# A change to a kernel

A Trainium2 kernel in raw Bass. Each change is traced through the code before it is run; then its result is given, and at the end why.

## The inputs

From the reference program:

~~~python
D_MODEL = 1024
BATCH = 1
SEQ = 256
DEPTH = 2
HEAD_DIM = 64
ROPE_THETA = 10000.0
EPS = 1e-6
Q_BLOCK = 128
A_HEADS = 4
MOBA_BLOCK = 256
MOBA_TOPK = 3
B_HEADS = 8
B_KV_HEADS = 2
WINDOW = 128
C_HEADS = 4
C_HALF = HEAD_DIM // 2
N_BRANCH = 3
D_FF = 2816
CONV_W = 3
A_W = A_HEADS * HEAD_DIM
B_QW = B_HEADS * HEAD_DIM
B_KVW = B_KV_HEADS * HEAD_DIM
C_W = C_HEADS * HEAD_DIM
IN_SIZES = (A_W, A_W, A_W, B_QW, B_KVW, B_KVW, C_W, C_W, C_W, N_BRANCH * D_MODEL)
IN_COLS = sum(IN_SIZES)
SPLIT_POINTS = tuple(np.cumsum(IN_SIZES)[:-1].tolist())
DEPTH_2 = 4
N_MIXERS = 3
RET_HEADS = 4
RET_DK = D_MODEL // RET_HEADS
RET_DV = 2 * RET_DK
RET_CHUNK = 128
GN_EPS = 1e-5
LRU_WIDTH = (5 * D_MODEL) // 4
LRU_BLOCKS = 10
LRU_BLOCK_DIM = LRU_WIDTH // LRU_BLOCKS
CONV_WIDTH = 4
LRU_C = 8.0
MLA_HEADS = 8
MLA_NOPE = 128
MLA_ROPE = 64
MLA_V = 128
MLA_Q_RANK = 384
MLA_KV_RANK = 256
ATTN_BLOCK = 128
D_FF_2 = 4 * D_MODEL
ROPE_BASE = 10000.0
LN_EPS = 1e-5
RMS_EPS = 1e-6
def setup_inputs(seed=0):
    out = dict(first_inputs(seed))
    for name, value in second_inputs(seed + 1).items():
        if name != "x":
            out[name + "_2"] = value
    return out
def setup_inputs(seed=0):
    import zlib
    import numpy as np
    out = dict(_drawn_inputs(seed))
    spreads = {}
    factors = {'qn_a': 8.0,
     'kn_a': 8.0,
     'qn_b': 8.0,
     'kn_b': 8.0,
     'sinks': 7.847,
     'qn_c': 4.759,
     'kn_c': 4.295,
     'subln': 4.365,
     'mlp_norm': 3.463,
     'conv_b': 5.791,
     'ret_gn_g_2': 8.0,
     'lru_conv_b_2': 8.0,
     'lru_b_a_2': 8.0,
     'lru_b_x_2': 8.0,
     'mla_q_norm_2': 8.0,
     'mla_kv_norm_2': 8.0,
     'mla_w_uq_2': 3.663}
    for name, (base, spread) in spreads.items():
        noise = np.random.default_rng([zlib.crc32(name.encode()), seed]).standard_normal(out[name].shape)
        drawn = base * np.exp(spread * noise) if base else spread * noise
        out[name] = __import__('jax').numpy.asarray(drawn.astype(out[name].dtype))
    for name, factor in factors.items():
        out[name] = (out[name] * factor).astype(out[name].dtype)
    return out
~~~

## The kernel

This version passes the check below. Parts that the changes do not touch are left out, as marked.

~~~python
from contextlib import ExitStack
import numpy as np
import concourse.bass as bass
from concourse import mybir
ALU = mybir.AluOpType
ACT = mybir.ActivationFunctionType
F32 = mybir.dt.float32
F32R = mybir.dt.float32r
I32 = mybir.dt.int32
AX = mybir.AxisListType.X
P = 128
S = 256
TT = S // P
D = 1024
DT = D // P
DEPTH = 2
ROWS_DMAS = 5 * DEPTH
HD = 64
EPS = 1e-6
# ... lines 20 to 28 left out
FFT = FF // P
# ... lines 30 to 32 left out
MH, NOPE, ROPE, MV, QR, KVR = 8, 128, 64, 128, 384, 256
FF2 = 4096
NSLOT, SLOT = 5, 2048
AHEAD = 3
NBANK = 4
MAP = P + S
C_ID = 0
C_CAUSAL = C_ID + P
# ... lines 41 to 48 left out
PF_ATTN, PF_MLP, PF_CB, PF_CW = 0, 8, 16, 60
PF = 192
G_RET, G_LCW, G_LCB, G_BA, G_BX, G_LAM, G_QN, G_KN = 0, 32, 72, 82, 92, 102, 112, 115
G_ALL = 117
NORMS = 8
TAIL, HALVES = 3, 2
T_QA, T_KA, T_QB, T_KB, T_QC, T_KC, T_SUB = 0, 64, 128, 192, 256, 288, 320
# ... lines 56 to 60 left out
    causal = np.where(k <= q, 0.0, -1e30)
# ... lines 62 to 94 left out
        self.r, self.uses, self.fills, self.seq = r, uses, fills, seq
# ... lines 96 to 98 left out
        self.n, self.uses, self.fills = n, [0] * n, [0] * n
# ... lines 100 to 109 left out
def plan():
    slots, banks, tabs, his = Ring(NSLOT), Ring(NBANK), Ring(1), Ring(1)
    def rows(name, tt):
        for h in range(HALVES):
            banks.take(name, (tt, h))
            his.take(name, (tt, h))
    def bank(name, ns, hi=False):
        for n in ns:
            banks.take(name, n)
            if hi:
                his.take(name, n)
    def slot(name, ns, cols=SLOT, dmas=1):
        for n in ns:
            slots.take(name, n, weight=16 * dmas).cols = cols
# ... lines 124 to 249 left out
    for c in range(6, 10):
        slot("lw", [c])
        bank("lw", [c])
    for g in range(2):
        his.take("lru", g)
    slot("lwo", range(5))
    layer_norm(2)
# ... lines 257 to 288 stand in the diff
    layer_norm(5)
    retention(1)
    layer_norm(6)
    mlp(3)
    layer_norm(7)
    return slots, banks, tabs, his
def build(nc, I, out):
    slots, banks, tabs, his = plan()
    with ExitStack() as ctx:
# ... lines 298 to 302 left out
        wlo = [sb(f"slot_lo_{r}", SLOT, dt=F32R) for r in range(NSLOT)]
        whi = [sb(f"slot_hi_{r}", SLOT, dt=F32R) for r in range(NSLOT)]
        raw = [nc.alloc_sbuf_tensor_at(f"slot{r}", [P, SLOT], F32, offset=base + r * SLOT * 4) for r in range(NSLOT)]
# ... lines 306 to 311 left out
        parg = sb("parg", G_ALL)
# ... lines 313 to 317 left out
        arena = sb("arena", 17408)
        zeros = sb("zeros", 512, dt=mybir.dt.bfloat16)
        bank = [ctx.enter_context(nc.psum_tensor(f"bank{r}", [P, 512], F32)) for r in range(NBANK)]
        acc = ctx.enter_context(nc.psum_tensor("acc", [P, TT, D], F32))
        def area(at, *shape):
            n = int(np.prod(shape))
            a = arena[:, at:at + n]
            if len(shape) == 2:
                return a.rearrange("p (a b) -> p a b", b=shape[1])
            if len(shape) == 3:
                return a.rearrange("p (a b c) -> p a b c", b=shape[1], c=shape[2])
            return a
        ident = con[:, C_ID:C_ID + P]
        causal = con[:, C_CAUSAL:C_CAUSAL + MAP]
        band = con[:, C_BAND:C_BAND + MAP]
        cosr, sinr, cos4, sin4 = (trig[:, i, :] for i in range(4))
# ... lines 334 to 358 left out
        rg = area(10240, 16, S)
        rsd = area(14336, RH, MAP)
        lu, lr, li, la, lth, lgt = (area(i * 2560, LT, S) for i in range(6))
        lwa = area(15360, LT, P)
        lwx = tab[:, 0:LW].rearrange("p (n e) -> p n e", e=P)
        mc = area(0, TT, 640)
        mcn = area(1280, TT, 640)
# ... lines 366 to 372 stand in the diff
        mkn = area(11008, 8, S)
        mv = area(13056, TT, D)
        mtm = area(3072, 4, 512)
        y2 = xn
        def parts(i, at, j, jat, *shape):
            n = int(np.prod(shape))
            return [spl[k][:, c:c + n].rearrange("p (a b) -> p a b", b=shape[-1]) if len(shape) == 2 else
                    spl[k][:, c:c + n].rearrange("p (a b c) -> p a b c", b=shape[1], c=shape[2])
                    for k, c in ((i, at), (j, jat))]
        hT = parts(0, 0, 0, 2048, DT, S)
        yT1 = parts(1, 0, 1, 2048, DT, S)
        mrgs = parts(0, 0, 0, 2048, DT, S)
# ... lines 385 to 391 stand in the diff
        slot_full = [sem(f"slot_full{r}") for r in range(NSLOT)]
        slot_hi = [sem(f"slot_hi{r}") for r in range(NSLOT)]
        slot_lo = [sem(f"slot_lo{r}") for r in range(NSLOT)]
        slot_free = [sem(f"slot_free{r}") for r in range(NSLOT)]
        bank_full = [sem(f"bank_full{r}") for r in range(NBANK)]
        bank_read = [sem(f"bank_read{r}") for r in range(NBANK)]
# ... lines 398 to 403 left out
        V = {n: sem(n) for n in names}
        block = ctx.enter_context(nc.Block())
        def full(eng, u):
            eng.wait_ge(bank_full[u.r], u.uses + 1)
# ... lines 408 to 414 left out
            def ahead(self, u):
                self.upto(u.seq + AHEAD)
        def evacuated(eng, u):
            eng.wait_ge(bank_read[u.r], u.uses + 2)
        @block.sync
        def _(sp):
            def load(u, *moves):
                sp.wait_ge(slot_free[u.r], u.uses + 1)
                for dst, src in moves:
                    sp.dma_start(dst, src).then_inc(slot_full[u.r], 16)
            def columns(w, c, n=256, k=8):
# ... lines 426 to 431 stand in the diff
                    return (raw[r][:, :].rearrange("p (k n) -> p k n", n=D),
                            w[c:c + 2 * P, :].rearrange("(k p) n -> p k n", p=P))
                return at
            def put(u, what):
                load(u, what(u.r))
            def gain(half, name, L):
                sp.dma_start(tab[:, half * D:(half + 1) * D], I[name][L:L + 1].to_broadcast([P, D]))\
# ... lines 439 to 441 left out
            for L in range(DEPTH):
                def of(name):
                    return I[name][L]
                for i, c in enumerate((*CHUNKS, *range(9, 21))):
# ... lines 446 to 453 left out
                    if i == 5:
                        for at, n, name in ((T_QA, 64, "qn_a"), (T_KA, 64, "kn_a"), (T_QB, 64, "qn_b"), (T_KB, 64, "kn_b"),
# ... lines 456 to 458 left out
                            sp.dma_start(tokc[:, at:at + n], I[name][L:L + 1]
                                          .to_broadcast([P, n])).then_inc(V["tok_loaded"], 16)
# ... lines 461 to 502 left out
            def retention(n):
# ... lines 504 to 507 left out
                sp.wait_ge(V["tab_free"], u.uses + 1)
                sp.dma_start(tab[:, 0:RH * MAP], I["decay"]).then_inc(V["tab_full"], 16)
# ... lines 510 to 517 left out
            for c in range(5):
                put(slots["lw", c], columns(I["lru_w_in_2"][0], LW + c * 256))
                if c == 2:
                    sp.wait_ge(V["tab_free"], tabs["lg", 0].uses + 1)
# ... lines 522 to 526 left out
            for c in range(5):
                if c == 1:
                    layer_norm(2)
                put(slots["lwo", c], rows(I["lru_w_o_2"][0], c * 256))
            mlp(1)
            def part(u, per, at, w, c, n):
                k = w.shape[0] // P
# ... lines 534 to 542 stand in the diff
                c0, c1 = (2 * i) * (NOPE + ROPE), (2 * i + 1) * (NOPE + ROPE)
                load(u, part(u, 384, 0, w, c0, NOPE), part(u, 384, NOPE, w, c1, NOPE),
                     part(u, 384, 2 * NOPE, w, c0 + NOPE, ROPE), part(u, 384, 2 * NOPE + ROPE, w, c1 + NOPE, ROPE))
            for g in range(2):
                put(slots["mukv", g], columns(I["mla_w_ukv_2"][0], g * D, D, 2))
            for c in range(4):
                put(slots["mwo", c], rows(I["mla_w_o_2"][0], c * 256))
# ... lines 550 to 559 left out
        def _(pe):
            done = []
            def mm(o, w, m, start=True, stop=True, inc=None, transpose=False):
                if transpose:
                    i = nc.tensor.transpose(o, w, ident)
                else:
                    i = nc.tensor.matmul(o, w, m, start=start, stop=stop)
                if inc is not None:
                    i.then_inc(inc, 1)
                elif done:
                    i.then_inc(done.pop(0), 1)
            def product(o, ws, ms, start, stop, inc=None):
                for i, (a, b) in enumerate(((0, 0), (0, 1), (1, 0))):
                    mm(o, ws(a), ms(b), start and i == 0, stop and i == 2, inc if i == 2 else None)
            def freed(u):
                done.append(slot_free[u.r])
            def flush():
                while done:
                    pe.drain().then_inc(done.pop(0), 1)
            def wait(sem, value):
                flush()
                pe.wait_ge(sem, value)
            def arrived(u):
                pe.wait_ge(slot_lo[u.r], u.uses + 1)
# ... lines 584 to 587 left out
            def open_bank(u):
                pe.wait_ge(bank_read[u.r], u.uses + 1)
                return bank[u.r], bank_full[u.r]
            def token_rows(u, o, tt, end=None, fresh=()):
                w, n = wide(u.r), 256
                for k in range(DT):
                    if fresh and k % 4 == 0:
                        evacuated(pe, fresh[k // 4])
                    product(o[:, tt * n:(tt + 1) * n], lambda i: hT[i][:, k, tt * P:(tt + 1) * P],
                            lambda i: w[i][:, k, 0:n], k == 0, k == DT - 1, end if k == DT - 1 else None)
            def token_major(u, b):
                arrived(u)
                o, end = open_bank(b)
                for tt in range(TT):
                    token_rows(u, o, tt, end if tt == TT - 1 else None)
                freed(u)
            def rows_turned(name, src, tt, ready, count):
                flush()
                for h in range(HALVES):
                    pe.wait_ge(ready, count + HALVES * tt + h + 1)
                    o, end = open_bank(banks[name, (tt, h)])
                    for j in range(4):
# ... lines 610 to 616 stand in the diff
                        turned(1)
                    for i, (u, b) in enumerate(pairs):
                        if tt == 0:
                            arrived(u)
                            opened[i] = open_bank(b)
# ... lines 622 to 628 stand in the diff
                o, end = open_bank(b)
                for j in range(2):
                    for tt in range(TT):
                        mm(o[:, j * S + tt * P:j * S + (tt + 1) * P], back[:, i, tt, j * P:(j + 1) * P], None,
                           inc=end if (j, tt) == (1, 1) else None, transpose=True)
# ... lines 634 to 643 left out
            def transposes(b, src, f, nf=2):
                o, end = open_bank(b)
                for j in range(nf):
                    for tt in range(TT):
                        mm(o[:, j * S + tt * P:j * S + (tt + 1) * P], src[:, tt, (f + j) * P:(f + j + 1) * P], None,
                           inc=end if (j, tt) == (nf - 1, TT - 1) else None, transpose=True)
# ... lines 650 to 661 left out
            def tail(us, lhs, ready, turned):
                for tt in range(TT):
                    for i, u in enumerate(us):
                        last = i == TAIL - 1
# ... lines 666 to 672 left out
            def project(name, n, lhs, ready, turned):
                def of(c):
                    return lambda i: lhs[i][:, 2 * c:2 * c + 2, :]
                for c in range(n - TAIL):
                    ready(c)
                    accumulate(slots[name, c], of(c), c == 0)
                flush()
                tail([slots[name, c] for c in range(n - TAIL, n)], [of(c) for c in range(n - TAIL, n)],
                     lambda i: ready(n - TAIL + i), turned)
# ... lines 682 to 694 left out
            def in_sbuf(name, keys=range(4)):
                flush()
                for u in {banks[name, k].r: banks[name, k] for k in keys}.values():
                    evacuated(pe, u)
# ... lines 699 to 702 left out
            def softmax_scores(name, ms, pairs):
                for m in ms:
                    o, end = open_bank(banks[name, m])
                    ab = pairs(m)
                    for tt in range(TT):
                        c0, n = tt * P, (tt + 1) * P
                        for i, (q, k) in enumerate(ab):
                            mm(o[:, c0:c0 + n], q[:, tt * P:(tt + 1) * P], k[:, 0:n], i == 0, i == len(ab) - 1,
                               end if tt == 1 and i == len(ab) - 1 else None)
# ... lines 712 to 722 left out
            def ln_turned(n):
                return lambda tt: rows_turned(f"ln{n}", x, tt, V["ln_scaled"], 4 * n)
# ... lines 725 to 848 left out
            def retention(n):
# ... lines 850 to 860 left out
                wait(V["rot_out"], (8, 19)[n])
# ... lines 862 to 879 left out
                project(k + "wo", 8, ryT, lambda c: pe.wait_ge(V["ry_ready"], 8 * n + c + 1), ln_turned(6 if n else 0))
# ... lines 881 to 889 left out
            for f in range(LT):
                in_sbuf("lw", [f // 2])
                o, end = open_bank(banks["lg", f])
                mm(o[:, 0:S], lwa[:, f, :], lu[:, f, :])
                mm(o[:, S:2 * S], lwx[:, f, :], lu[:, f, :], inc=end)
            done.append(V["tab_free"])
            for c in range(6, 10):
# ... lines 897 to 970 stand in the diff
            flush()
        def col(a, n=1):
            return stat[:, a:a + n]
        def spread(a, *shape):
            n = len(shape)
            if n == 2:
                return a.rearrange("p (a o) -> p a o", o=1).to_broadcast([P, *shape])
# ... lines 978 to 983 left out
        BN, MV, LVAR, LSTD, LR = 444, 480, 488, 490, 492
        C_SSQ, C_VAR, C_STD, C_R = 496, 500, 504, 508
        PROD, JUNK, LSUM, LNEG, LSSQ = 512, 576, 820, 822, 824
        LEPS = 826
        SM = 580
        def sm(g, k, tt=None, j=None):
            a = SM + (g * 6 + k) * 8
            if tt is None:
                return col(a, 8)
            return col(a + tt * 4 + j) if j is not None else col(a + tt * 4, 4)
# ... lines 994 to 1007 left out
        def turned_heads(tts, c, nh, n, cc, ss, tm):
            v, o0, o1 = head_rows(qk, c, nh, n), head_rows(tm[0], 0, nh, n), head_rows(tm[1], 0, nh, n)
            def table(a, b, e):
                return con[:, a:a + TT * n].rearrange("p (t o n) -> p t o n", o=1, n=n)[:, :, :, b:e]\
                    .to_broadcast([P, TT, nh, e - b])
# ... lines 1013 to 1021 left out
        def _(act):
            A = nc.scalar.activation
            def copy(o, i, u, func=ACT.Copy, **kw):
                return A(o, i, func, **kw).then_inc(bank_read[u.r], 1)
# ... lines 1026 to 1078 left out
            def hi_part(name, k, o):
                u = banks[name, k]
                full(act, u)
                k = k if isinstance(k, int) else k[1]
                A(o[0][:, 2 * k:2 * k + 2, :], bank[u.r][:, :].rearrange("p (a s) -> p a s", s=S), ACT.Copy)\
                    .then_inc(V["hi_out"], 1)
# ... lines 1085 to 1115 left out
                def turned(js, g):
                    for i, j in enumerate(js):
                        u = banks[f"pt{L}", j]
                        full(act, u)
                        copy(pt1[:, g % 2, i, :], bank[u.r][:, 0:MAP], u)
# ... lines 1121 to 1182 left out
            def copies(name, k, dst, func=ACT.Copy):
                u = banks[name, k]
                full(act, u)
                copy(dst, bank[u.r][:, :].rearrange("p (a s) -> p a s", s=dst.shape[-1]), u, func=func)
# ... lines 1187 to 1212 left out
            def project(name, n):
                for c in range(n - 1):
                    weights.ahead(slots[name, c])
# ... lines 1216 to 1251 left out
            for c in range(5):
# ... lines 1253 to 1255 left out
                for j in range(2):
                    f = 2 * c + j
                    i = A(lu[:, f, :], bank[u.r][:, j * S:(j + 1) * S], ACT.Identity,
                          scale=parg[:, G_LCW + 30 + f:G_LCW + 31 + f], bias=parg[:, G_LCB + f:G_LCB + f + 1])
# ... lines 1260 to 1268 left out
            for g in range(2):
                fs = slice(5 * g, 5 * g + 5)
# ... lines 1271 to 1273 left out
                act.drain()
                A(lr[:, fs, :], la[:, fs, :], ACT.Square).then_inc(V["lru_exp"], 1)
                weights.ahead(slots["lw", 7 + g])
            for g in range(2):
                fs = slice(5 * g, 5 * g + 5)
                act.wait_ge(V["lru_ratio"], g + 1)
                A(lth[:, fs, :], lth[:, fs, :], ACT.Sqrt).then_inc(V["lru_root"], 1)
# ... lines 1281 to 1283 left out
            for g in range(2):
                fs = slice(5 * g, 5 * g + 5)
                act.wait_ge(V["lru_product"], g + 1)
                A(lyT[0][:, fs, :], lr[:, fs, :], ACT.Copy).then_inc(V["hi_out"], 1)
            project("lwo", 5)
            layer_norm(2)
            weights.ahead(slots["lwo", 4])
# ... lines 1291 to 1331 stand in the diff
            layer_norm(5)
            weights.ahead(slots["w2_2", 16])
            retention(1)
            layer_norm(6)
# ... lines 1336 to 1339 left out
        def _(dve):
            T, TS, TTO = nc.vector.tensor_copy, nc.vector.tensor_scalar, nc.vector.tensor_tensor
            STT, RED = nc.vector.scalar_tensor_tensor, nc.vector.tensor_reduce
            def d():
                dve.drain()
            def split(u):
                dve.wait_ge(slot_hi[u.r], u.uses + 1)
# ... lines 1347 to 1349 left out
            def lo_part(name, k, o):
                u = banks[name, k]
                dve.wait_ge(V["hi_out"], his[name, k].uses + 1)
                k = k if isinstance(k, int) else k[1]
                TTO(o[1][:, 2 * k:2 * k + 2, :], bank[u.r][:, :].rearrange("p (a s) -> p a s", s=S),
                    f32(o[0][:, 2 * k:2 * k + 2, :]), ALU.subtract).then_inc(bank_read[u.r], 1)
            nc.vector.memset(col(LEPS), LN_EPS)
            nc.vector.memset(zeros[:, :], 0.0).then_inc(V["zeroed"], 1)
            def params_out():
                u = banks["par", 0]
                full(dve, u)
                for i in range(DEPTH):
# ... lines 1362 to 1364 left out
                    last = T(par[:, i, 188:192], o[:, 60:64])
                last.then_inc(bank_read[u.r], 1)
            def lo_rows(name, tt):
                for h in range(HALVES):
                    u = banks[name, (tt, h)]
                    dve.wait_ge(V["hi_out"], his[name, (tt, h)].uses + 1)
                    o = [part[:, 4 * h:4 * h + 4, tt * P:(tt + 1) * P] for part in hT]
                    TTO(o[1], bank[u.r][:, :].rearrange("p (a s) -> p a s", s=P), f32(o[0]), ALU.subtract)\
                        .then_inc(bank_read[u.r], 1)
# ... lines 1374 to 1661 left out
            def copies(name, k, dst):
                u = banks[name, k]
                full(dve, u)
                T(dst, bank[u.r][:, :].rearrange("p (a s) -> p a s", s=dst.shape[-1])).then_inc(bank_read[u.r], 1)
# ... lines 1666 to 1698 left out
            def project(name, n):
                for c in range(n - 1):
                    weights.ahead(slots[name, c])
            def softplus():
                TS(col(SPZ, LT), parg[:, G_LAM:G_LAM + LT], -1.0, None, ALU.mult)
                d()
                TTO(col(SPA, LT), parg[:, G_LAM:G_LAM + LT], col(SPZ, LT), ALU.max).then_inc(V["softplus_in"], 1)
# ... lines 1706 to 1728 left out
            def rotated(u, c, s, first, n):
                full(dve, u)
                if n - first >= 2:
                    dve.wait_ge(V["rot_out"], n - 1)
                tm = rtm
                i = bank[u.r][:, :].rearrange("p (a s) -> p a s", s=S)
                for k, table in enumerate((c, s)):
# ... lines 1736 to 1755 stand in the diff
                    weights.ahead(slots[k + "w", c])
                if n == 0:
                    u = banks["par", 1]
                    full(dve, u)
                    T(parg[:, :], bank[u.r][:, 0:G_ALL]).then_inc(bank_read[u.r], 1)
# ... lines 1761 to 1770 left out
                for h in range(RH):
                    b = banks[k + "s", h]
                    full(dve, b)
                    TTO(rsd[:, h, :], bank[b.r][:, 0:MAP], tab[:, h * MAP:(h + 1) * MAP], ALU.mult)\
                        .then_inc(bank_read[b.r], 1)
                dve.drain().then_inc(V["tab_free"], 1)
                for h in range(RH):
                    weights.ahead(slots[k + "w", 16 + 2 * h])
                    us = [banks[k + "o", 2 * h + tt] for tt in range(TT)]
# ... lines 1780 to 1791 left out
                    for tt, u in enumerate(us):
                        TS(ro[:, tt, h * RDV:(h + 1) * RDV], bank[u.r][:, :], col(MV + 2 * tt), col(LR + tt),
                           ALU.subtract, ALU.mult).then_inc(bank_read[u.r], 1)
# ... lines 1795 to 1828 left out
            for c in range(5):
# ... lines 1830 to 1832 left out
                for sh in (1, 2, 3):
                    for j in range(2):
                        f = 2 * c + j
                        tap = G_LCW + 10 * (3 - sh) + f
                        last = STT(out=lu[:, f, sh:S], in0=bank[u.r][:, j * S:(j + 1) * S - sh],
# ... lines 1838 to 1840 left out
                last.then_inc(bank_read[u.r], 1)
            weights.ahead(slots["lw", 5])
            for g in range(2):
                fs = slice(5 * g, 5 * g + 5)
# ... lines 1845 to 1847 left out
                TTO(lr[:, fs, :], lr[:, fs, :], spread(col(SP + 5 * g, 5), 5, S), ALU.mult).then_inc(V["lru_nl"], 1)
            weights.ahead(slots["lw", 6])
            for g in range(2):
                fs = slice(5 * g, 5 * g + 5)
# ... lines 1852 to 1855 left out
            for g in range(2):
                fs = slice(5 * g, 5 * g + 5)
# ... lines 1858 to 1867 left out
            for g in range(2):
                fs = slice(5 * g, 5 * g + 5)
                TTO(lr[:, fs, :], lr[:, fs, :], lgt[:, fs, :], ALU.mult).then_inc(V["lru_product"], 1)
            for g in range(2):
                fs = slice(5 * g, 5 * g + 5)
                dve.wait_ge(V["hi_out"], his["lru", g].uses + 1)
                TTO(lyT[1][:, fs, :], lr[:, fs, :], f32(lyT[0][:, fs, :]), ALU.subtract).then_inc(V["lru_y"], 1)
                if g == 0:
                    weights.ahead(slots["lw", 9])
            project("lwo", 5)
            layer_norm(2)
            weights.ahead(slots["lwo", 4])
# ... lines 1880 to 1948 stand in the diff
            layer_norm(5)
            weights.ahead(slots["w2_2", 16])
            retention(1)
            layer_norm(6)
# ... lines 1953 to 1956 left out
        def _(pool):
            TTO, T, TS = nc.gpsimd.tensor_tensor, nc.gpsimd.tensor_copy, nc.gpsimd.tensor_scalar
            for L in range(DEPTH):
# ... lines 1960 to 1962 left out
                pool.drain()
                gained_heads(TTO, QC1, 32, ((T_QC, 8), (T_KC, 8)))
                pool.drain()
                turned_heads(TTO, QC1, 16, 32, C_CC32, C_SS32, tmc)
                pool.drain()
# ... lines 1968 to 1979 left out
            def rotate(u, n, tm, out1, out2):
# ... lines 1981 to 1983 left out
                TTO(out2, c[:, S:2 * S], s[:, 0:S], ALU.add).then_inc(V["rot_out"], 1)
# ... lines 1985 to 2011 left out
~~~

## The check

Each version is built for the chip and then run in the instruction-level simulator with its race detector on. The run must end, and the outputs must be finite and agree with the reference within bounds. A version can fail by a data race, a semaphore race, a deadlock, NaN or inf, wrong values, a read of memory that it has not written, or a refusal by the build. The simulator fills memory that was never written with NaN and refuses most reads of bytes that still belong to an earlier tile. The race detector takes semaphore waits and drains, with what follows from them, as order. Queue order serves between TensorE's matmuls and transposes, except in the row-tile case below; on another engine it does not order a compute instruction's write after an earlier compute instruction's read, whatever the distance. It also counts as data races, when nothing orders them, two engines on one PSUM bank and 32-partition quadrant, reads included; two matmuls from different row tiles of one tiling mode into one bank and quadrant; and two Pool instructions in which different Q7 cores both read or both write the same 16 partitions, the cores being counted from each operand's start partition. A wait on an engine's compute instruction covers its earlier compute instructions. Most reads of SBUF or PSUM bytes last written under another tensor's name are refused, padding included.

## Change 1, to the kernel above

~~~diff
--- before.py
+++ after.py
@@ -257,32 +257,32 @@
     mlp(1)
     layer_norm(3)
     rows("ln3", 0)
+    slot("mw", [0, 1])
+    bank("mw", [0])
+    rows("ln3", 1)
+    bank("mw", [1])
     slot("mw", [2], dmas=2)
-    slot("mw", [0])
-    bank("mw", [2, 0])
-    rows("ln3", 1)
+    bank("mw", [2])
+    bank("mc", [0, 1])
     bank("mk", [0])
-    slot("mw", [1])
-    bank("mw", [1])
-    bank("mc", range(3))
-    for f in range(3):
+    for f in range(5):
         his.take("mc", f)
     for i in range(4):
         slot("muq", [i], 3 * 2 * (NOPE + ROPE), dmas=4)
-        bank("mq", [i])
-        if i % 2 == 0:
-            bank("mq", [4 + i // 2])
-    slot("mukv", [0])
-    bank("mkv", [0, 1, 4, 6])
-    slot("mukv", [1])
-    bank("mkv", [2, 3, 5, 7])
-    bank("ms", range(4))
-    bank("ms", range(4, 8))
+        bank("mq", ([0, 4], [1], [2, 5], [3])[i])
+        if i == 0:
+            bank("mc", [2])
+    slot("mukv", range(2))
+    bank("mkv", range(4))
+    bank("ms", range(8))
+    bank("mkv", [4, 6])
     bank("mp", range(4))
     bank("my", range(2))
+    bank("mkv", [5, 7])
     bank("mp", range(4, 8))
+    bank("mt", range(2), True)
     bank("my", range(2, 4))
-    bank("mt", range(4), True)
+    bank("mt", range(2, 4), True)
     slot("mwo", range(4))
     layer_norm(4)
     mlp(2)
@@ -366,7 +366,6 @@
         sc2 = area(0, 2, 4, MAP)
         pt2 = area(3072, 2, 4, MAP)
         mcsq = area(15104, TT, 640)
-        mcg = area(6144, 5, S)
         mkp = area(7424, S)
         mqr = area(7936, 4, S)
         mqn = area(8960, 8, S)
@@ -385,7 +384,7 @@
         hid = parts(1, 0, 1, 1536, 3, 2, S)
         ryT = parts(0, 0, 1, 0, 16, S)
         lyT = parts(0, 0, 1, 0, LT, S)
-        mcT = parts(0, 0, 0, 2048, 5, S)
+        mcT = parts(1, 0, 1, 2048, 5, S)
         yT2 = parts(1, 0, 1, 2048, DT, S)
         def f32(a):
             return a.bitcast(F32)
@@ -426,6 +425,11 @@
                 def at(r):
                     return (raw[r][:, 0:k * n].rearrange("p (k n) -> p k n", n=n),
                             w[:, c:c + n].rearrange("(k p) n -> p k n", p=P))
+                return at
+            def half(w, c, i, n=512, to=0):
+                def at(r):
+                    return (raw[r][:, :].rearrange("p (k n) -> p k n", n=512)[:, :, to:to + n],
+                            w[i * 512:(i + 1) * 512, c:c + n].rearrange("(k p) n -> p k n", p=P))
                 return at
             def rows(w, c):
                 def at(r):
@@ -534,9 +538,9 @@
                 return (raw[u.r][:, 0:k * per].rearrange("p (k n) -> p k n", n=per)[:, :, at:at + n],
                         w[:, c:c + n].rearrange("(k p) n -> p k n", p=P))
             u, w = slots["mw", 2], I["mla_w_in_2"][0]
+            for i in range(2):
+                put(slots["mw", i], half(w, 0, i))
             load(u, part(u, 256, 0, w, QR + 128, 192), part(u, 256, 192, w, QR + KVR, ROPE))
-            for c in range(2):
-                put(slots["mw", c], columns(w, c * 256))
             layer_norm(4)
             for i in range(4):
                 u, w = slots["muq", i], I["mla_w_uq_2"][0]
@@ -610,7 +614,24 @@
                         f = 4 * h + j
                         mm(o[:, j * P:(j + 1) * P], src[:, tt, f * P:(f + 1) * P], None, inc=end if j == 3 else None,
                            transpose=True)
-            def head(name, turned, pairs, held=()):
+            def half_rows(u, o, tt, i, end=None):
+                w = [part[u.r][:, :].rearrange("p (k n) -> p k n", n=512) for part in (whi, wlo)]
+                for k in range(4):
+                    product(o[:, :], lambda a: hT[a][:, 4 * i + k, tt * P:(tt + 1) * P], lambda a: w[a][:, k, :],
+                            (i, k) == (0, 0), (i, k) == (1, 3), end if (i, k) == (1, 3) else None)
+            def wide_head(name, turned, us, bs):
+                for tt in range(TT):
+                    if tt:
+                        turned(1)
+                    o, end = open_bank(bs[tt])
+                    for i, u in enumerate(us):
+                        if tt == 0:
+                            arrived(u)
+                        evacuated(pe, banks[name, (tt, i)])
+                        half_rows(u, o, tt, i, end)
+                        if tt:
+                            freed(u)
+            def head(name, turned, pairs):
                 opened = {}
                 for tt in range(TT):
                     if tt:
@@ -622,7 +643,7 @@
                         o, end = opened[i]
                         token_rows(u, o, tt, end if tt else None,
                                    [banks[name, (tt, h)] for h in range(HALVES)] if i == 0 else ())
-                        if tt and u not in held:
+                        if tt:
                             freed(u)
             def turned_back(i, src, b):
                 evacuated(pe, src)
@@ -897,74 +918,115 @@
                 two_tiles(slots["lw", c], banks["lw", c])
             project("lwo", 5, lyT, lambda c: pe.wait_ge(V["lru_y"], 1 if c < 2 else 2), ln_turned(2))
             mlp(1, ln_turned(3))
+            wide_head("ln3", ln_turned(3), [slots["mw", i] for i in range(2)], [banks["mw", tt] for tt in range(TT)])
             u = slots["mw", 2]
-            head("ln3", ln_turned(3), [(slots["mw", c], banks["mw", c]) for c in (2, 0)], held=(u,))
+            arrived(u)
+            o, end = open_bank(banks["mw", 2])
+            for tt in range(TT):
+                token_rows(u, o, tt, end if tt else None)
+            def latents(fs, b):
+                o, end = open_bank(banks["mc", b])
+                for i, f in enumerate(fs):
+                    for tt in range(TT):
+                        mm(o[:, i * S + tt * P:i * S + (tt + 1) * P], mcn[:, tt, f * P:(f + 1) * P], None,
+                           inc=end if (f, tt) == (fs[-1], 1) else None, transpose=True)
+            wait(V["cn_ready"], 1)
+            latents((0, 1), 0)
+            latents((2,), 1)
             o, end = open_bank(banks["mk", 0])
             w = wide(u.r)
             for k in range(DT):
                 product(o[:, 0:S], lambda i: w[i][:, k, P:2 * P],
                         lambda i: hT[i][:, k, :], k == 0, k == DT - 1, end if k == DT - 1 else None)
             freed(u)
-            token_major(slots["mw", 1], banks["mw", 1])
-            wait(V["cn_ready"], 1)
-            for i in range(3):
-                transposes(banks["mc", i], mcn, 2 * i, 2 if i < 2 else 1)
             wait(V["mcT_ready"], 3)
             for i in range(4):
                 u = slots["muq", i]
                 arrived(u)
                 w = [part[u.r][:, 0:3 * 384].rearrange("p (k n) -> p k n", n=384) for part in (whi, wlo)]
-                o, end = open_bank(banks["mq", i])
-                for j in range(2):
+                def straight():
+                    o, end = open_bank(banks["mq", i])
+                    for j in range(2):
+                        for k in range(3):
+                            product(o[:, j * S:(j + 1) * S], lambda a: w[a][:, k, j * P:(j + 1) * P],
+                                    lambda a: mcT[a][:, k, :], k == 0, k == 2, end if (j, k) == (1, 2) else None)
+                def turning(o, end):
                     for k in range(3):
-                        product(o[:, j * S:(j + 1) * S], lambda a: w[a][:, k, j * P:(j + 1) * P],
-                                lambda a: mcT[a][:, k, :], k == 0, k == 2, end if (j, k) == (1, 2) else None)
+                        product(o[:, (i % 2) * S:(i % 2 + 1) * S],
+                                lambda a: w[a][:, k, 2 * NOPE:3 * NOPE],
+                                lambda a: mcT[a][:, k, :], k == 0, k == 2, end if (i % 2, k) == (1, 2) else None)
                 if i % 2 == 0:
-                    turned, turned_end = open_bank(banks["mq", 4 + i // 2])
-                for k in range(3):
-                    product(turned[:, (i % 2) * S:(i % 2 + 1) * S],
-                            lambda a: w[a][:, k, 2 * NOPE:3 * NOPE],
-                            lambda a: mcT[a][:, k, :], k == 0, k == 2, turned_end if (i % 2, k) == (1, 2) else None)
+                    straight()
+                    both = open_bank(banks["mq", 4 + i // 2])
+                    turning(*both)
+                else:
+                    turning(*both)
+                    straight()
                 freed(u)
+                if i == 0:
+                    wait(V["cn_ready"], 2)
+                    latents((3, 4), 2)
+            wait(V["mcT_ready"], 5)
+            def kv(g):
+                u = slots["mukv", g]
+                return u, [part[u.r][:, :].rearrange("p (k h n) -> p k h n", h=4, n=256) for part in (whi, wlo)]
             for g in range(2):
-                u = slots["mukv", g]
+                u, w = kv(g)
                 arrived(u)
-                w = [part[u.r][:, :].rearrange("p (k h n) -> p k h n", h=4, n=256) for part in (whi, wlo)]
                 for i in range(2):
                     o, end = open_bank(banks["mkv", 2 * g + i])
                     for j in range(2):
                         for k in range(2):
                             product(o[:, j * S:(j + 1) * S], lambda a: w[a][:, k, 2 * i + j, 0:P],
                                     lambda a: mcT[a][:, 3 + k, :], k == 0, k == 1, end if (j, k) == (1, 1) else None)
+            def mla_pairs(h):
+                p = 64 * (h % 2)
+                return [(mqn[:, h, :], mkn[:, h, :]), (mqr[p:p + 64, h // 2, :], mkp[p:p + 64, :])]
+            def mla_values(g):
+                u, w = kv(g)
                 for tt in range(TT):
                     o, end = open_bank(banks["mkv", 4 + 2 * tt + g])
                     for k in range(2):
                         product(o[:, :], lambda a: mcT[a][:, 3 + k, tt * P:(tt + 1) * P],
                                 lambda a: w[a][:, k, :, P:2 * P], k == 0, k == 1, end if k == 1 else None)
                 freed(u)
-            def mla_pairs(h):
-                p = 64 * (h % 2)
-                return [(mqn[:, h, :], mkn[:, h, :]), (mqr[p:p + 64, h // 2, :], mkp[p:p + 64, :])]
-            wait(V["rot_out"], 11)
-            in_sbuf("mq", range(4))
-            in_sbuf("mkv", range(8))
-            softmax_scores("ms", range(8), mla_pairs)
-            for g in range(2):
+            def mla_transposes(g):
                 wait(V["mla_probs"], g + 1)
                 for j in range(4):
                     prob_transposes("mp", banks["mp", 4 * g + j], sc2[:, g, j, :])
-                in_sbuf("mp", range(4 * g, 4 * g + 4))
-                for tt in range(TT):
-                    o, end = open_bank(banks["my", 2 * g + tt])
-                    for j in range(4):
-                        h = 4 * g + j
+            def mla_weighted(g):
+                opened = [open_bank(banks["my", 2 * g + tt]) for tt in range(TT)]
+                in_sbuf("mkv", [4 + g, 6 + g])
+                for j in range(4):
+                    h = 4 * g + j
+                    in_sbuf("mp", [h])
+                    for tt in range(TT):
+                        o, end = opened[tt]
                         weighted(o[:, j * P:(j + 1) * P], pt2[:, g, j, :],
                                  lambda k, h=h: mv[:, k, h * P:(h + 1) * P], tt, end if j == 3 else None)
-            in_sbuf("my")
-            for i in range(4):
-                transposes(banks["mt", i], y2, 2 * i)
-            in_sbuf("mt")
-            project("mwo", 4, yT2, lambda c: None, ln_turned(4))
+            def mla_turned(g):
+                in_sbuf("my", [2 * g, 2 * g + 1])
+                for i in (2 * g, 2 * g + 1):
+                    transposes(banks["mt", i], y2, 2 * i)
+            def mla_ready(c):
+                if c == 1:
+                    mla_turned(1)
+                in_sbuf("mt", [c])
+            wait(V["rot_out"], 10)
+            in_sbuf("mq", range(4))
+            in_sbuf("mkv", range(2))
+            softmax_scores("ms", range(4), mla_pairs)
+            wait(V["rot_out"], 11)
+            in_sbuf("mkv", range(2, 4))
+            softmax_scores("ms", range(4, 8), mla_pairs)
+            mla_values(0)
+            mla_transposes(0)
+            mla_weighted(0)
+            mla_values(1)
+            mla_transposes(1)
+            mla_turned(0)
+            mla_weighted(1)
+            project("mwo", 4, yT2, mla_ready, ln_turned(4))
             mlp(2, ln_turned(5))
             retention(1)
             mlp(3, lambda tt: None)
@@ -1291,41 +1353,70 @@
             mlp(1)
             layer_norm(3)
             weights.ahead(slots["w2_1", 16])
-            weights.ahead(slots["mw", 2])
+            weights.ahead(slots["mw", 0])
+            for tt in range(TT):
+                u = banks["mw", tt]
+                full(act, u)
+                copy(mc[:, tt, 0:512], bank[u.r][:, :], u)
+                evacuated(act, u)
+                last = A(mcsq[:, tt, 0:QR], mc[:, tt, 0:QR], ACT.Square, accum_out=col(C_SSQ + tt))
+            last.then_inc(V["ckv_squared"], 1)
+            act.wait_ge(V["ckv_var"], 1)
+            A(col(C_STD, 2), col(C_VAR, 2), ACT.Sqrt).then_inc(V["ckv_std"], 1)
+            weights.ahead(slots["mw", 1])
+            def latents(fs):
+                for f in fs:
+                    u = banks["mc", (0, 0, 1, 2, 2)[f]]
+                    full(act, u)
+                    j = (0, 1, 0, 0, 1)[f]
+                    A(mcT[0][:, f, :], bank[u.r][:, j * S:(j + 1) * S], ACT.Copy, scale=parg[:, G_QN + f:G_QN + f + 1])\
+                        .then_inc(V["hi_out"], 1)
+            latents(range(3))
             u = banks["mw", 2]
             full(act, u)
             copy(mc[:, :, 512:640], bank[u.r][:, :].rearrange("p (t n) -> p t n", t=TT)[:, :, 0:P], u)
-            for c in range(2):
-                weights.ahead(slots["mw", c])
-                copies("mw", c, mc[:, :, c * 256:(c + 1) * 256])
-            for c in range(3):
-                evacuated(act, banks["mw", c])
-            for i, (c0, n) in enumerate(((0, QR), (QR, KVR))):
-                for tt in range(TT):
-                    last = A(mcsq[:, tt, c0:c0 + n], mc[:, tt, c0:c0 + n], ACT.Square, accum_out=col(C_SSQ + 2 * i + tt))
+            evacuated(act, u)
+            for tt in range(TT):
+                last = A(mcsq[:, tt, QR:QR + KVR], mc[:, tt, QR:QR + KVR], ACT.Square, accum_out=col(C_SSQ + 2 + tt))
             last.then_inc(V["ckv_squared"], 1)
-            act.wait_ge(V["ckv_var"], 1)
-            A(col(C_STD, 4), col(C_VAR, 4), ACT.Sqrt).then_inc(V["ckv_std"], 1)
-            for f in range(3):
-                n = 2 if f < 2 else 1
-                evacuated(act, banks["mc", f])
-                A(mcT[0][:, 2 * f:2 * f + n, :], mcg[:, 2 * f:2 * f + n, :], ACT.Copy).then_inc(V["hi_out"], 1)
+            act.wait_ge(V["ckv_var"], 2)
+            A(col(C_STD + 2, 2), col(C_VAR + 2, 2), ACT.Sqrt).then_inc(V["ckv_std"], 1)
+            u = banks["mk", 0]
+            full(act, u)
+            copy(mkp[:, :], bank[u.r][:, 0:S], u)
+            weights.ahead(slots["mw", 2])
             for i in range(4):
-                weights.ahead(slots["muq", i])
+                if i % 2:
+                    copies("mq", 4 + i // 2, mqr[:, i - 1:i + 1, :])
                 copies("mq", i, mqn[:, 2 * i:2 * i + 2, :])
-            for g in range(2):
-                weights.ahead(slots["mukv", g])
-                for i in (2 * g, 2 * g + 1):
-                    copies("mkv", i, mkn[:, 2 * i:2 * i + 2, :])
-            for g in range(2):
+                if i == 0:
+                    latents((3, 4))
+                if i < 3:
+                    weights.ahead(slots["muq", i])
+            for i in range(4):
+                copies("mkv", i, mkn[:, 2 * i:2 * i + 2, :])
+            weights.ahead(slots["muq", 3])
+            def mla_exps(g):
                 exps("mla_max", "mla_probs", g, g + 1, (NOPE + ROPE) ** -0.5, sc2)
+            def values_out(g):
+                copies("mkv", 4 + g, mv[:, 0:1, g * 512:(g + 1) * 512])
+            mla_exps(0)
+            weights.ahead(slots["mukv", 0])
+            values_out(0)
+            mla_exps(1)
+            values_out(1)
             for j in range(4):
                 u = banks["mp", 4 + j]
                 full(act, u)
                 copy(pt2[:, 1, j, :], bank[u.r][:, 0:MAP], u)
-            for i in range(4):
+            for i in range(2):
                 hi_part("mt", i, yT2)
-            project("mwo", 4)
+            weights.ahead(slots["mukv", 1])
+            weights.ahead(slots["mwo", 0])
+            for i in range(2, 4):
+                hi_part("mt", i, yT2)
+            for c in range(1, 3):
+                weights.ahead(slots["mwo", c])
             layer_norm(4)
             weights.ahead(slots["mwo", 3])
             mlp(2)
@@ -1736,20 +1827,18 @@
                     last = TTO(tm[:, 2 * (n % 2) + k, :].rearrange("p (a s) -> p a s", s=S), i,
                                table.rearrange("p (o s) -> p o s", o=1).to_broadcast([P, 2, S]), ALU.mult)
                 last.then_inc(bank_read[u.r], 1)
-            def exchanged(u, i, out, n):
-                full(dve, u)
-                w = out.shape[-1] * (out.shape[1] if len(out.shape) == 3 else 1)
+            def exchanged(a, i):
+                w = a.shape[1] * S
                 def of(a, rows=slice(0, P)):
                     return a[rows, 0:w].rearrange("p (a s) -> p a s", s=S)
-                def table(a, rows=slice(0, P)):
-                    return a[rows, :].rearrange("p (o s) -> p o s", o=1).to_broadcast([a[rows, :].shape[0], w // S, S])
+                def table(t, rows=slice(0, P)):
+                    return t[rows, :].rearrange("p (o s) -> p o s", o=1).to_broadcast([t[rows, :].shape[0], w // S, S])
                 for b in range(4):
                     r, to = slice(32 * b, 32 * b + 32), slice(32 * (b ^ 1), 32 * (b ^ 1) + 32)
-                    TTO(of(mtm[:, 2 * i + 1, :], to), of(bank[u.r], r), table(sin4, r), ALU.mult)
-                TTO(of(mtm[:, 2 * i, :]), of(bank[u.r]), table(cos4), ALU.mult).then_inc(bank_read[u.r], 1)
-                d()
-                TTO(out if len(out.shape) == 3 else out.rearrange("p (a s) -> p a s", s=S), of(mtm[:, 2 * i, :]),
-                    of(mtm[:, 2 * i + 1, :]), ALU.add).then_inc(V["rot_out"], 1)
+                    TTO(of(mtm[:, 2 * i + 1, :], to), a[r, :, :], table(sin4, r), ALU.mult)
+                TTO(of(mtm[:, 2 * i, :]), a, table(cos4), ALU.mult)
+                d()
+                TTO(a, of(mtm[:, 2 * i, :]), of(mtm[:, 2 * i + 1, :]), ALU.add).then_inc(V["rot_out"], 1)
             def retention(n):
                 k, n0 = f"r{n}", (0, 11)[n]
                 for c in (8, 9):
@@ -1880,69 +1969,79 @@
             mlp(1)
             layer_norm(3)
             weights.ahead(slots["w2_1", 16])
-            weights.ahead(slots["mw", 2])
             weights.ahead(slots["mw", 0])
-            exchanged(banks["mk", 0], 0, mkp, 8)
-            weights.ahead(slots["mw", 1])
-            dve.wait_ge(V["ckv_squared"], 1)
-            TS(col(C_VAR, 2), col(C_SSQ, 2), 1.0 / QR, EPS, ALU.mult, ALU.add)
-            TS(col(C_VAR + 2, 2), col(C_SSQ + 2, 2), 1.0 / KVR, EPS, ALU.mult, ALU.add).then_inc(V["ckv_var"], 1)
-            dve.wait_ge(V["ckv_std"], 1)
-            nc.vector.reciprocal(col(C_R, 4), col(C_STD, 4))
-            d()
-            for i, (c0, n) in enumerate(((0, QR), (QR, KVR))):
+            def normed(i, c0, n):
+                dve.wait_ge(V["ckv_squared"], i + 1)
+                TS(col(C_VAR + 2 * i, 2), col(C_SSQ + 2 * i, 2), 1.0 / n, EPS, ALU.mult, ALU.add).then_inc(V["ckv_var"], 1)
+                dve.wait_ge(V["ckv_std"], i + 1)
+                nc.vector.reciprocal(col(C_R + 2 * i, 2), col(C_STD + 2 * i, 2))
+                d()
                 for tt in range(TT):
                     last = TS(mcn[:, tt, c0:c0 + n], mc[:, tt, c0:c0 + n], col(C_R + 2 * i + tt), None, ALU.mult)
-            last.then_inc(V["cn_ready"], 1)
-            for i in range(3):
-                u = banks["mc", i]
+                last.then_inc(V["cn_ready"], 1)
+            def latents(fs):
+                for f in fs:
+                    u, j = banks["mc", (0, 0, 1, 2, 2)[f]], (0, 1, 0, 0, 1)[f]
+                    dve.wait_ge(V["hi_out"], his["mc", (1, 1, 2, 4, 4)[f]].uses + 1)
+                    last = STT(out=mcT[1][:, f, :], in0=bank[u.r][:, j * S:(j + 1) * S],
+                               scalar=parg[:, G_QN + f:G_QN + f + 1], in1=f32(mcT[0][:, f, :]), op0=ALU.mult,
+                               op1=ALU.subtract).then_inc(V["mcT_ready"], 1)
+                    if f in (1, 2, 4):
+                        dve.drain().then_inc(bank_read[u.r], 1)
+            normed(0, 0, QR)
+            weights.ahead(slots["mw", 1])
+            latents(range(3))
+            normed(1, QR, KVR)
+            weights.ahead(slots["mw", 2])
+            latents((3, 4))
+            weights.ahead(slots["muq", 0])
+            evacuated(dve, banks["mk", 0])
+            exchanged(mkp.rearrange("p (a s) -> p a s", s=S), 1)
+            weights.ahead(slots["muq", 1])
+            evacuated(dve, banks["mq", 4])
+            exchanged(mqr[:, 0:2, :], 0)
+            weights.ahead(slots["muq", 2])
+            evacuated(dve, banks["mq", 5])
+            exchanged(mqr[:, 2:4, :], 1)
+            def mla_max(g):
+                masked_max("ms", range(4 * g, 4 * g + 4), sc2, g, causal, (NOPE + ROPE) ** -0.5, "mla_max")
+            def values_out(g):
+                u = banks["mkv", 6 + g]
                 full(dve, u)
-                for j in range(2 if i < 2 else 1):
-                    f = 2 * i + j
-                    last = TS(mcg[:, f, :], bank[u.r][:, j * S:(j + 1) * S], parg[:, G_QN + f:G_QN + f + 1], None,
-                              ALU.mult)
-                last.then_inc(bank_read[u.r], 1)
-            for f in range(3):
-                n = 2 if f < 2 else 1
-                dve.wait_ge(V["hi_out"], his["mc", f].uses + 1)
-                TTO(mcT[1][:, 2 * f:2 * f + n, :], mcg[:, 2 * f:2 * f + n, :], f32(mcT[0][:, 2 * f:2 * f + n, :]),
-                    ALU.subtract).then_inc(V["mcT_ready"], 1)
-            for i in range(4):
-                weights.ahead(slots["muq", i])
-                if i % 2:
-                    exchanged(banks["mq", 4 + i // 2], i // 2, mqr[:, i - 1:i + 1, :], 9 + i // 2)
-            def values_out(i):
-                tt, g = i // 2, i % 2
-                u = banks["mkv", 4 + i]
-                full(dve, u)
-                T(mv[:, tt, g * 512:(g + 1) * 512], bank[u.r][:, :]).then_inc(bank_read[u.r], 1)
-            weights.ahead(slots["mukv", 0])
-            values_out(0)
-            values_out(2)
-            weights.ahead(slots["mukv", 1])
-            values_out(1)
-            values_out(3)
-            for g in range(2):
-                masked_max("ms", range(4 * g, 4 * g + 4), sc2, g, causal, (NOPE + ROPE) ** -0.5, "mla_max")
-            for g in range(2):
-                dve.wait_ge(V["mla_probs"], g + 1)
-                nc.vector.reciprocal(sm(g, 4), sm(g, 2))
-                d()
-                if g == 0:
-                    for j in range(4):
-                        u = banks["mp", j]
-                        full(dve, u)
-                        T(pt2[:, 0, j, :], bank[u.r][:, 0:MAP]).then_inc(bank_read[u.r], 1)
-                    d()
+                T(mv[:, 1, g * 512:(g + 1) * 512], bank[u.r][:, :]).then_inc(bank_read[u.r], 1)
+            def mla_out(g):
                 for tt in range(TT):
                     u = banks["my", 2 * g + tt]
                     full(dve, u)
                     TTO(y2[:, tt, g * 512:(g + 1) * 512].rearrange("p (h n) -> p h n", n=P),
                         bank[u.r][:, :].rearrange("p (h n) -> p h n", n=P), spread(sm(g, 4, tt), 4, P), ALU.mult)\
                         .then_inc(bank_read[u.r], 1)
-            for i in range(4):
+            def mla_divisors(g):
+                dve.wait_ge(V["mla_probs"], g + 1)
+                nc.vector.reciprocal(sm(g, 4), sm(g, 2))
+                d()
+            mla_max(0)
+            weights.ahead(slots["muq", 3])
+            mla_max(1)
+            values_out(0)
+            mla_divisors(0)
+            for j in range(4):
+                u = banks["mp", j]
+                full(dve, u)
+                T(pt2[:, 0, j, :], bank[u.r][:, 0:MAP]).then_inc(bank_read[u.r], 1)
+            mla_out(0)
+            weights.ahead(slots["mukv", 0])
+            values_out(1)
+            mla_divisors(1)
+            for i in range(2):
                 lo_part("mt", i, yT2)
-            project("mwo", 4)
+            mla_out(1)
+            weights.ahead(slots["mukv", 1])
+            weights.ahead(slots["mwo", 0])
+            for i in range(2, 4):
+                lo_part("mt", i, yT2)
+            for c in range(1, 3):
+                weights.ahead(slots["mwo", c])
             layer_norm(4)
             weights.ahead(slots["mwo", 3])
             mlp(2)
~~~

### Trace

1. Hunks in order.
- Plan: slots become mw0, mw1, mw2. Banks become ln3(0,\*), mw0, ln3(1,\*), mw1, mw2, mc0, mc1, mk0, mq0, mq4, mc2, mq1, mq2, mq5, mq3, mkv0-3, ms0-7, mkv4, mkv6, mp0-3, my0-1, mkv5, mkv7, mp4-7, mt0-1, my2-3, mt2-3. `his` takes five mc entries.
- `mcg` goes; `mcT` moves from `spl[0]` to `spl[1]`.
- SP: `half` loads 512 rows by 512 columns into a slot.
- PE: `half_rows` and `wide_head` are new, `held` goes, and the MLA section is reordered.
- ACT: new copies, split norm, scaled latents, values 4 and 5, and a new `weights.ahead` order.
- DVE: `exchanged` works in place in SBUF; norm, latents and outputs are split.

2. Bank order on PE. With ln3(0,0) called bank 0: mw0=2, ln3(1,\*)=3,0, mw1=1, mw2=2, mc0=3, mc1=0, mk0=1, mq0=2, mq4=3, mc2=0, mq1=1, mq2=2, mq5=3, mq3=0, mkv0-3=1,2,3,0, ms=1,2,3,0 twice, mkv4=1, mkv6=2, mp0-3=3,0,1,2, my0=3, my1=0, mkv5=1, mkv7=2, mp4-7=3,0,1,2, mt0=3, mt1=0, my2=1, my3=2, mt2=3, mt3=0. `open_bank` calls follow this, with mq4 opened at i=0 and kept in `both`. At i=1 `turning(*both)` writes the second half, and only then does `end` fire. No mismatch.

3. Does each bank use give one read increment? mw0, mw1, mw2 and mk0: one ACT `copy` each. mc0, mc1, mc2: `if f in (1, 2, 4)` gives one drain increment each. mq0-5 and mkv0-5: ACT. mkv6 and mkv7: DVE. mp0-3 DVE, mp4-7 ACT; my and mt DVE. The counts hold.

4. Weights. `mla_w_in_2` has 704 columns. `half` puts rows 512i..512i+511, columns 0..511, as [128, 4, 512], exactly 2048 per partition. `half_rows` pairs `hT` chunk 4i+k with it; start falls on (0,0), stop and `end` on (1,3). The output is 512 fp32, one bank. mw2 holds columns 512..703 and the rope columns again, so `mc[:, :, 512:640]` and `P:2 * P` for mk0 are right. SP loads mw0, mw1, mw2 in ring order; `u` stays mw2, since `put` rebinds nothing outside.

5. Is `hT` complete before it is read? `evacuated(pe, banks[name, (tt, i)])` covers half i of token tile tt. After tt=1, i=1 all four are covered, so mw2 and mk0 are covered too. `mcT` in `spl[1]` does not overwrite `hT` before mk0 reads it. The old tenants there are `hid` and, above it, `ryT`, last read by PE before mc0's transposes; mc0's full increment covers those reads.

6. Slot ring, mw0=m: muq0-3=m+3..6, mukv=m+7,8, mwo=m+9..12, five slots. ACT `ahead(mw0)` reaches m+3, needing m-2 freed by the mlp. `ahead(mw2)` reaches m+5 and needs mw0 freed, which happens in `wide_head`. At i=0 it reaches m+6 (mw1); at i=1, m+7, needing mw2, freed after mk0, which precedes. At i=2, m+8 needs muq0. `ahead(muq3)` needs muq1, `ahead(mukv0)` muq2, `ahead(mukv1)` muq3, `ahead(mwo0)` mukv0, freed in `mla_values(0)`. `ahead(mwo1)` needs mukv1, freed in `mla_values(1)`. DVE reaches m+6 before `exchanged` of mk0 and m+8 before waiting for mq5, so PE gets muq3. No cycle.

7. The norm chain. ACT copies mw0 and mw1, squares and increments `ckv_squared` to 1; DVE gives var 1, ACT std 1, DVE cn_ready 1. PE computes mw2 and mc0-1. ACT takes latents 0-2 and only then copies mw2; PE's mq0 waits for that, but mk0 only needs bank 1, whose mw1 was copied. DVE `normed(1)` waits for 2, given after mw2's copy. DVE `ahead(mw2)` needs ACT past mk0; PE issued mk0 before its wait on cn_ready 2. This closes as well. ACT's read of `mc` after its own write has `evacuated(act, u)` between.

8. ACT now writes `mc` (arena 0..1279) once mw0 is full, before all of `hT` is done. Can a layer-norm read there be open? ACT has taken the tt=1 rows by then, so PE's transposes and the `ln_scaled` behind them are done; only DVE's `lo_rows`, from PSUM and `hT` to `hT`, remains among printed lines. Other parts of `layer_norm` are left out.

9. Latents. hi_out counts for f=0..4 match `his["mc", (1, 1, 2, 4, 4)[f]]`. For mc0 DVE waits until ACT has read f=1 as well, so no two engines share the bank; mc2 likewise. ACT applies `scale=parg[...]`, a per-partition operand ScalarE takes (the Trainium skill, ScalarE: scale may be a [128,1] operand). The DVE STT has one PSUM tensor, SBUF in1 and a scalar all starting at partition 0: legal. mcT_ready 3 precedes muq, 5 precedes mkv.

10. `exchanged` in place. The four TTOs read `a[r]` and `sin4[r]`, both SBUF, both in quadrant b; only the output is in another quadrant. The Trainium skill on VectorE names two SBUF inputs in different quadrants as the hazard, and that does not occur. The final add writes `a` after `d()`, which orders it behind the reads. `mtm` pair 1 serves mk and mq5; the `d()` inside the middle call stands between. Reading starts after `evacuated(dve, ...)`, so ACT's copy is in. rot_out goes 9, 10, 11; heads 0-3 need mkp and mqr 0-1 (10), heads 4-7 mqr 2-3 (11).

11. Arena overlaps. `sc2` (0..3071) covers mc and mcn: DVE writes after ms0 is full, behind PE's waits on cn_ready 2 and mcT_ready 5. `pt2` (3072..6143) covers `mtm`: mp0 follows PE's wait for rot_out 11. Both orders pass through semaphores.

12. Values and outputs. mkv4+g goes to `mv[:, 0:1]`, mkv6+g to `mv[:, 1]`, matching 4+2·tt+g; `in_sbuf("mkv", [4 + g, 6 + g])` waits for both. `mla_weighted` interleaves two banks, each group finished within one `weighted` call. For g=1, my2 and my3 need mp6 and mp7, copied by ACT before mt0. DVE takes mt0-1 before my2-3, and PE issues mt0-1 first. y2 columns 0..511 go to mt0-1.

13. `yT2` also covers `mcT` in `spl[1]`. mt0's hi is written after mt0 is full, issued after `mla_values(1)`, the last reader of `mcT`. Ordered.

14. `mla_ready(1)` issues transposes, so a second call would add bank_full increments. `project` calls `ready(0)` once; within `tail` the call is in left-out lines 666-672. Whether it is limited to tt=0 is not shown and is no printed fault. At the first call, mt2 needs mt0 read and mt3 needs mt1 read, both independent of mwo's tail.

15. Weighing: no printed line yields a race, cycle or wrong index. The riskiest new access is the `mcT`/`yT2` sharing and the in-place rotation; mt0's full wait and `d()` close them. The residual risk is the hidden tail call and layer-norm scratch. The forecast is a pass.

Verdict before the run: it passes the check (chance of passing: 80 in 100).

### Result

The version passed the check. It also gave the right result on a Trainium2 chip.

## Why change 1 passed

A near version failed with a data race:

~~~text
RaceCondition: Single-core race (core 0)
WRITE(arena) without proper synchronization with prior op READ(arena) which is DVE instruction #1113, but this WRITE is only synchronized with DVE instructions through #1112.
Prior Instruction I-20645 : DVE TensorTensor out=[dt.float32@arena_set+7424:[[17408, 128], [1, 256]]] in=[dt.float32@arena_set+3072:[[17408, 128], [1, 256]], dt.float32@arena_set+3584:[[17408, 128], [1, 256]]] op=AluOpType.add  update:S[rot_out]++1
[cut]
~~~

From that version to this one:

~~~diff
--- before.py
+++ after.py
@@ -1997,5 +1997,5 @@
             weights.ahead(slots["muq", 0])
             evacuated(dve, banks["mk", 0])
-            exchanged(mkp.rearrange("p (a s) -> p a s", s=S), 0)
+            exchanged(mkp.rearrange("p (a s) -> p a s", s=S), 1)
             weights.ahead(slots["muq", 1])
             evacuated(dve, banks["mq", 4])
~~~

In `exchanged`, the last `TTO` reads `mtm` pair `i` with no drain after it, so the next call must not write that pair unless a drain, or a wait that covers that `TTO`, stands between. The rule comes from the stated check and the message: on DVE, queue order does not order a write after an earlier read.

Here the calls use pairs 1, 0 and 1. The mk add reads 256 columns from 4096 and 256 from 4608, and the mq4 call writes 3072 to 4095. The mq4 call's own `d()` drains the mk add before the mq5 call reuses pair 1. PE's `wait(V["rot_out"], 11)` orders all three before `pt2` overwrites `mtm`.

The near version passed 0 for mk. The message's add reads 3072 and 3584, pair 0, and writes `mkp` at 7424. The cut message does not name the writer. It is likely the mq4 call's first product, into `mtm[:, 1, :]` at 3584. `evacuated(dve, banks["mq", 4])` waits for ACT's copies, which do not depend on the mk add. The last DVE drain before that product is then the mk call's own `d()`, ahead of the add, which fits order only "through #1112".

The kernel before the change also used pair 0 for both mk and mq4. There the norm's `d()` after `nc.vector.reciprocal(col(C_R, 4), col(C_STD, 4))` stood between them. The change moves the two calls together.

The trace in hindsight. The forecast was right. Step 10 decided it: "`mtm` pair 1 serves mk and mq5; the `d()` inside the middle call stands between". It leaves unsaid that mq4 takes the other pair, the fact the near version breaks. Step 8 rested on the left-out parts of `layer_norm`, step 14 on the hidden lines of `tail`, and step 12 on the hidden `weighted`. The pass settles the two open doubts for this checker: the layer-norm scratch, and how often `mla_ready(1)` is called.

To carry over. When a change moves two calls of a helper next to each other on VectorE and they share scratch, check which scratch index each call gets. Then find the drain or wait between one call's last read and the next write of that index.
